# A change to a kernel

A Trainium2 kernel in Tile for eight cores. Each change is traced through the code before it is run; then its result is given, and at the end why.

## The inputs

From the reference program:

~~~python
D_MODEL = 1024
BATCH = 1
SEQ = 2048
DEPTH = 1
D_MIX = D_MODEL
D_CONV = D_MIX // 2
D_REC = D_MIX - D_CONV
CONV_WIDTH = 31
REC_EXPAND = 128
REC_HEADS = D_REC // REC_EXPAND
REC_DK = REC_EXPAND
REC_DV = D_REC // REC_HEADS
CHUNK = 64
D_IN = 2 * D_CONV + 4 * D_REC
IN_SPLITS = (D_CONV, 2 * D_CONV, 2 * D_CONV + D_REC, 2 * D_CONV + 2 * D_REC, 2 * D_CONV + 3 * D_REC)
N_GROUPS = 4
EXPERTS_PER_GROUP = 8
N_EXPERTS = N_GROUPS * EXPERTS_PER_GROUP
TOP_K = 2
D_EXPERT = D_MODEL // 4
EXPERT_BLOCK = 128
EPS = 1e-6
kernel_name = "hybrid_conv_hgrn2_hmoe_adaln"
_drawn_inputs = setup_float32
def setup_float32(seed: int = 0) -> dict:
    key = jax.random.key(0)
    ks = jax.random.split(key, 24)
    nrm = jax.random.normal
    f32 = jnp.float32
    L, D = DEPTH, D_MODEL
    return {
        "x": nrm(ks[0], (BATCH, SEQ, D), f32),
        "c": nrm(ks[1], (BATCH, D), f32),
        "w_ada": nrm(ks[2], (L, D, 6 * D), f32) * (0.5 * D ** -0.5),
        "b_ada": nrm(ks[3], (L, 6 * D), f32) * 0.01,
        "g_pre_mix": 1.0 + 0.01 * nrm(ks[4], (L, D), f32),
        "g_post_mix": 1.0 + 0.01 * nrm(ks[5], (L, D), f32),
        "w_in": nrm(ks[6], (L, D, D_IN), f32) * D ** -0.5,
        "dw_kernel": nrm(ks[7], (L, CONV_WIDTH, D_CONV), f32) * CONV_WIDTH ** -0.5,
        "dw_bias": nrm(ks[8], (L, D_CONV), f32) * 0.01,
        "conv_ln_gain": 1.0 + 0.01 * nrm(ks[9], (L, D_CONV), f32),
        "conv_ln_bias": nrm(ks[10], (L, D_CONV), f32) * 0.01,
        "lb_logits": nrm(ks[11], (L + 1, D_REC), f32) * 0.1,
        "rec_norm_gain": 1.0 + 0.01 * nrm(ks[12], (L, REC_DV), f32),
        "w_out": nrm(ks[13], (L, D_MIX, D), f32) * D_MIX ** -0.5,
        "g_pre_ffn": 1.0 + 0.01 * nrm(ks[14], (L, D), f32),
        "g_post_ffn": 1.0 + 0.01 * nrm(ks[15], (L, D), f32),
        "w_router_group": nrm(ks[16], (L, D, N_GROUPS), f32) * D ** -0.5,
        "b_router_group": nrm(ks[17], (L, N_GROUPS), f32) * 0.01,
        "w_router_expert": nrm(ks[18], (L, D, N_EXPERTS), f32) * D ** -0.5,
        "b_router_expert": nrm(ks[19], (L, N_EXPERTS), f32) * 0.01,
        "w_gate": nrm(ks[20], (L, N_EXPERTS, D, D_EXPERT), f32) * D ** -0.5,
        "w_up": nrm(ks[21], (L, N_EXPERTS, D, D_EXPERT), f32) * D ** -0.5,
        "w_down": nrm(ks[22], (L, N_EXPERTS, D_EXPERT, D), f32) * D_EXPERT ** -0.5,
    }
def setup_float32(seed=0):
    import zlib
    import numpy as np
    out = dict(_drawn_inputs(seed))
    spreads = {}
    factors = {'g_post_mix': 3.306,
     'dw_bias': 2.996,
     'conv_ln_gain': 3.862,
     'conv_ln_bias': 3.623,
     'lb_logits': 3.434,
     'rec_norm_gain': 3.389,
     'g_post_ffn': 8.0,
     'b_router_expert': 2.958}
    for name, (base, spread) in spreads.items():
        noise = np.random.default_rng([zlib.crc32(name.encode()), seed]).standard_normal(out[name].shape)
        drawn = base * np.exp(spread * noise) if base else spread * noise
        out[name] = __import__('jax').numpy.asarray(drawn.astype(out[name].dtype))
    for name, factor in factors.items():
        out[name] = (out[name] * factor).astype(out[name].dtype)
    return out
def setup_inputs():
    return {k: jnp.asarray(v).astype(jnp.bfloat16) for k, v in setup_float32(0).items()}
~~~

## The kernel

This version passes the check below. Parts that the changes do not touch are left out, as marked.

~~~python
import numpy as np
from contextlib import ExitStack
import concourse.bass as bass
from concourse.libnrt import PhysicalAddress, logical_to_physical_core_id
from concourse.replica_groups import get_dma_mask_from_physical
from concourse.kernels.custom_comms.operand import DstId, remote_transfer
from concourse import mybir
A = mybir.AluOpType
AF = mybir.ActivationFunctionType
AX = mybir.AxisListType
ET = mybir.EngineType
f32, f32r, f16, bf, i32, u32 = (
    mybir.dt.float32, mybir.dt.float32r, mybir.dt.float16,
    mybir.dt.bfloat16, mybir.dt.int32, mybir.dt.uint32,
)
G8 = [list(range(8))]
NB = 19
NBU = 9
EPS = 1e-6
DBG = None
def input_shard_spec():
    c = ("core_a", "core_b", "hbm")
    return {"w_ada": (None, None, c), "b_ada": (None, c)}
def kernel(tc, ins, outs):
    nc = tc.nc
    V, S, PE, GP, SY = nc.vector, nc.scalar, nc.tensor, nc.gpsimd, nc.sync
    def dbg(name, ap, dt=f32):
        if DBG is not None:
            DBG(nc, name, ap, dt)
# ... lines 30 to 49 left out
    pid = nc.sync.partition_id()
    with ExitStack() as es:
        cp = es.enter_context(tc.sbuf_pool(name="cp", bufs=1))
        dp = es.enter_context(tc.tile_pool(name="dp", bufs=1, space=bass.MemoryType.DRAM))
        psA = es.enter_context(tc.psum_pool(name="psA", bufs=4))
        psB = es.enter_context(tc.psum_pool(name="psB", bufs=4))
        def pA(shape=(128, 512), dt=f32):
            return psA.tile(list(shape), dt, name="pa")
        def pB(shape=(128, 512), dt=f32):
            return psB.tile(list(shape), dt, name="pb")
        S.preload_act_table_set("natural_log_exp_and_others")
        ct_ = cp.tile([128, const_np.shape[1]], f32, name="const_t")
        core = cp.tile([128, 24], f32, name="core_t")
        W = cp.tile([128, 6, 8, 512], bf, name="W")
        hall = dp.tile([2, 8, 128, 1024], bf, name="hall")
        Z = nc.dram_tensor("Zret", [2048, 1024], bf)
        Rb = [dp.tile([8, 128, 1024], bf, name=f"Rb{a}") for a in range(2)]
        rowd = dp.tile([4096], f32, name="rowd")
        u_d = [dp.tile([2, 128, 592], f16, name=f"u_d{i}") for i in range(2)]
        rowc = cp.tile([8, 128], bf, name="rowc")
        rowa = cp.tile([22, 128], bf, name="rowa")
        rowt = cp.tile([37, 128], bf, name="rowt")
        def flat(n):
            src = ins[n]
            return src[tuple(slice(None) for _ in src.shape)].flatten().rearrange("(k p) -> k p", p=128)
        rp_ = es.enter_context(tc.sbuf_pool(name="rp_", bufs=1))
        mx = es.enter_context(ExitStack())
        mp = mx.enter_context(tc.sbuf_pool(name="mp", bufs=1))
        p1s = ExitStack()
        xo = mp.tile([128, 2, 1024], bf, name="xo")
        p1 = p1s.enter_context(tc.sbuf_pool(name="p1", bufs=1))
        wada = p1.tile([128, 8, 768], bf, name="wada")
        xh = p1.tile([32, 1024], bf, name="xh")
        SY.dma_start(out=rowc[:], in_=flat("c"))
        SY.dma_start(out=xh[:], in_=ins["x"][0, bass.ds(((pid + 7) % 8) * 256 + 224, 32), :])
        SY.dma_start(out=xo[:], in_=ins["x"][0, bass.ds(pid * 256, 256), :].rearrange("(a p) c -> p a c", p=128))
        S.dma_start(out=ct_[:], in_=const_d[:, :])
# ... lines 87 to 89 left out
        S.dma_start(out=rowa[0:6, :], in_=flat("b_ada"))
        S.dma_start(out=rowa[6:14, :], in_=flat("g_pre_mix"))
        S.dma_start(out=rowa[14:22, :], in_=flat("lb_logits"))
        wi_src = ins["w_in"][0].rearrange("(k p) n -> p k n", p=128)
        def load_w(eng, sl):
            i = (3, 4, 0, 1, 2, 5)[sl]
            eng.dma_start(out=W[:, sl], in_=wi_src[:, :, i * 512:(i + 1) * 512])
        load_w(SY, 0)
        SY.dma_start(out=core[:], in_=core_d[bass.ds(pid, 1), :].partition_broadcast(128))
        wF, wI, wCV, wCG, wQ, wG = (W[:, i] for i in range(6))
        dwr = p1.tile([8, 4, 512], bf, name="dwr")
        V.memset(dwr[:], 0.0)
        GP.dma_start(out=dwr[0:7], in_=ins["dw_kernel"][0, 0:28, :].rearrange("(g j) c -> g j c", j=4))
        GP.dma_start(out=dwr[7:8, 0:3], in_=ins["dw_kernel"][0, 28:31, :].rearrange("(g j) c -> g j c", j=3))
# ... lines 104 to 109 left out
        wr = cp.tile([128, 8, 36], bf, name="wr")
        brow = cp.tile([128, 36], bf, name="brow")
        GP.dma_start(out=wr[:, :, 0:4], in_=ins["w_router_group"][0].rearrange("(k p) n -> p k n", p=128))
        GP.dma_start(out=wr[:, :, 4:36], in_=ins["w_router_expert"][0].rearrange("(k p) n -> p k n", p=128))
        GP.dma_start(out=brow[:, 0:4], in_=ins["b_router_group"][0:1, :].partition_broadcast(128))
        GP.dma_start(out=brow[:, 4:36], in_=ins["b_router_expert"][0:1, :].partition_broadcast(128))
        ident, causal, upper, iota = (ct_[:, i * 128:(i + 1) * 128] for i in range(4))
        tokid, reset16, tlc, repm = ct_[:, 512:528], ct_[:, 528:592], ct_[:, 592:594], ct_[:, 594:626]
        ident_b = cp.tile([128, 128], bf, name="ident_b")
        V.tensor_copy(ident_b[:], ident)
        eps_t = cp.tile([128, 1], f32, name="eps_t")
        V.memset(eps_t[:], EPS)
        ones_r = cp.tile([128, 2, 128], f32r, name="ones_r")
        ones_f = cp.tile([128, 2, 128], f32, name="ones_f")
        V.memset(ones_f[:, 0, :], 1.0 / 512.0)
        V.memset(ones_f[:, 1, :], 1.0 / 128.0)
        V.tensor_copy(ones_r[:], ones_f[:])
        def rstd_of(out, in_, scale):
            S.activation(out, in_, AF.Ln, bias=eps_t[:, 0:1], scale=scale)
            S.activation(out, out, AF.Exp, scale=-0.5)
        def sigmoid(out, in_, scale=-1.0, bias=0.0):
            S.activation(out, in_, AF.Exp, scale=scale, bias=bias)
            S.activation(out, out, AF.Ln, bias=1.0)
            S.activation(out, out, AF.Exp, scale=-1.0)
        mods = cp.tile([128, 8, 6], f32, name="mods")
        x2 = cp.tile([128, 2, 1024], f32, name="x2")
        W32 = cp.tile([128, 2, 4, 8], f32, name="W32")
        sel32 = cp.tile([128, 2, 4, 8], f32, name="sel32")
        cps_ = pA([128, 8], bf)
        PE.transpose(cps_[:], rowc[:], ident_b[0:8, 0:8])
        cv_ = p1.tile([128, 8], f32, name="cv_")
        V.tensor_copy(cv_[:], cps_[:])
        cnd = p1.tile([128, 8], f32, name="cnd")
        sigmoid(cnd[:], cv_[:])
        V.tensor_mul(cnd[:], cnd[:], cv_[:])
        chl = p1.tile([128, 8, 2], f16, name="chl")
# ... lines 146 to 153 left out
        vec = cp.tile([128, 2, 37], f32, name="vec")
        V.tensor_copy(vec[:, 0, 0:22], va_ps[:])
        def vc(n, k):
            j, o_ = off[n]
            return vec[:, j, o_:o_ + k]
        mo_l = p1.tile([128, 6], f32, name="mo_l")
        V.tensor_add(mo_l[:], mo_ps[:, :, 0], vc("b_ada", 6))
        V.tensor_add(mo_l[:], mo_l[:], mo_ps[:, :, 1])
        def gate_w(sl):
            V.tensor_copy(W[0:1, sl, 0, 0:1], mods[0:1, 0, 0:1])
# ... lines 164 to 169 left out
        ss = mp.tile([128, 3], f32, name="ss")
        junk = p1.tile([128, 1024], bf, name="junk")
# ... lines 172 to 176 left out
        xnT = p1.tile([128, 8, 288], f32, name="xnT")
        xn = [p1.tile([128, 1024], f32, name=f"xn{a}") for a in range(2)]
        xnh = p1.tile([32, 1024], f32, name="xnh")
# ... lines 180 to 189 left out
        a1 = mp.tile([128, 8], f32, name="a1")
        V.scalar_tensor_tensor(a1[:], mf[:, 8:16], 1.0, vc("g_pre_mix", 8), A.add, A.mult)
        hT = mp.tile([128, 2, 8, 288], f16, name="hT")
# ... lines 193 to 195 left out
        for k in range(8):
            V.tensor_sub(hT[:, 1, k, :], xnT[:, k, :], hT[:, 0, k, :])
        def proj(out, w, c0, halo=False):
            for j in range(2):
                for k in range(8):
                    PE.matmul(out, w[:, k, c0:c0 + 128], hT[:, j, k, (0 if halo else 32):288],
                              start=(k == 0 and j == 0), stop=(k == 7 and j == 1))
        dwr2 = p1.tile([8, 16, 4, 32], bf, name="dwr2")
# ... lines 204 to 207 left out
        dwc = mp.tile([128, 16, 8], f32, name="dwc")
        S.copy(dwc[:], dw_ps[:])
        wst = mp.tile([128, 16, 8, 32], bf, name="wst")
        lbv = mp.tile([128, 4], f32, name="lbv")
        oml = mp.tile([128, 4], f32, name="oml")
        noml = mp.tile([128, 4], f32, name="noml")
# ... lines 214 to 218 left out
        msk = mp.tile([128, 512], f32, name="msk")
# ... lines 220 to 222 left out
        p2 = mx.enter_context(tc.sbuf_pool(name="p2", bufs=1))
        tw = mx.enter_context(tc.sbuf_pool(name="tw", bufs=2))
        def big(nm, dt=f32, tag=None):
            return p2.tile([128, 4, 256], dt, name=nm, tag=tag or nm)
        def two(t, j):
            return t[:, 2 * j:2 * j + 2, :].rearrange("p h c -> p (h c)")
        def ch(ap):
            return ap.rearrange("p (n c) -> p n c", c=64)
        eb, ki, ke = big("eb"), big("ki"), big("ke")
        aL = mp.tile([128, 4, 4], f32, name="aL")
        for hp in range(2):
# ... lines 234 to 236 left out
            e1 = tw.tile([128, 512], f32, name="e1")
            sigmoid(e1[:], pf[:])
            lf = tw.tile([128, 512], f32, name="lf")
            kk_ = two(ki, hp)
            for j in range(2):
                h = 2 * hp + j
                sl = slice(j * 256, (j + 1) * 256)
                S.activation(lf[:, sl], e1[:, sl], AF.Ln, scale=oml[:, h:h + 1], bias=lbv[:, h:h + 1])
                V.tensor_scalar(kk_[:, sl], e1[:, sl], noml[:, h:h + 1], oml[:, h:h + 1], A.mult, A.add)
            bt = tw.tile([128, 512], f32, name="bt")
            V.tensor_tensor_scan(bt[:], msk[:], lf[:], 0.0, A.mult, A.add)
            ebp = two(eb, hp)
            S.activation(ebp, bt[:], AF.Exp)
            S.activation(bt[:], bt[:], AF.Exp, scale=-1.0)
            V.tensor_mul(kk_, kk_, bt[:])
            V.tensor_copy(aL[:, 2 * hp:2 * hp + 2, :].rearrange("p h n -> p (h n)"), ch(ebp)[:, :, 63])
            V.tensor_mul(ch(two(ke, hp)), ch(kk_), ch(ebp)[:, :, 63:64].to_broadcast([128, 8, 64]))
        vv = p2.tile([128, 2, 512], f32, name="vv")
        for a in range(2):
            pi = pA()
            for j in range(2):
                for k in range(8):
                    PE.matmul(pi[:], hT[:, j, k, 32 + a * 128:160 + a * 128], wI[:, k, :],
                              start=(k == 0 and j == 0), stop=(k == 7 and j == 1))
            S.copy(vv[:, a, :], pi[:])
        wo_src = ins["w_out"][0].rearrange("(k p) n -> p k n", p=128)
        for i in range(2):
            SY.dma_start(out=W[:, i], in_=wo_src[:, :, i * 512:(i + 1) * 512])
        wo = [W[:, 0], W[:, 1]]
        for t in range(16):
            GP.tensor_mul(wst[:, t], dwc[:, t].unsqueeze(2).to_broadcast([128, 8, 32]),
                          repm.unsqueeze(1).to_broadcast([128, 8, 32]))
        u = mp.tile([128, 4, 2, 296], f16, name="u")
        V.memset(u[:, :, :, 288:296], 0.0)
        urep = [p2.tile([128, 8, 588], f16, name=f"urep{i}") for i in range(2)]
        def conv_in(T):
            pg, pv = pA(), pA()
            proj(pg[:, 0:288], wCG, T * 128, True)
            proj(pv[:, 0:288], wCV, T * 128, True)
            e = tw.tile([128, 512], f32, name="e1")
            sigmoid(e[:, 0:288], pg[:, 0:288])
            V.tensor_mul(e[:, 0:288], pv[:, 0:288], e[:, 0:288])
            V.tensor_scalar_mul(e[:, 0:32], e[:, 0:32], core[:, 0:1])
            V.tensor_copy(u[:, T, 0, 0:288], e[:, 0:288])
            V.tensor_sub(u[:, T, 1, 0:288], e[:, 0:288], u[:, T, 0, 0:288])
            if T % 2:
                i = T // 2
                SY.dma_start(out=u_d[i][:].rearrange("t p s -> p t s"), in_=u[:, T - 1:T + 1].rearrange("p t h s -> p t (h s)"))
                for j in range(4):
                    SY.dma_start(out=urep[i][32 * j:32 * j + 32], in_=u_d[i][:].rearrange("t (q c) s -> c (t q) s", q=4)[:, :, j:j + 588])
        cA = mp.tile([128, 4, 5], f32, name="cA")
        cAx = mp.tile([128, 2, 8], f32, name="cAx")
        keT = p2.tile([128, 2, 4, 128], f32, name="keT")
        L = [p2.tile([128, 4, 128], f32, name=f"L{n}") for n in range(3)]
        pay = p2.tile([128, 516], f32, name="pay")
        L.append(pay[:, 0:512].rearrange("p (h e) -> p h e", h=4))
        def states():
# ... lines 294 to 298 left out
            for a in range(2):
                tp = pB()
                for h in range(4):
                    PE.transpose(tp[:, h * 128:(h + 1) * 128], ke[:, h, a * 128:(a + 1) * 128], ident)
                S.copy(keT[:, a, :, :].rearrange("p h d -> p (h d)"), tp[:])
            for n in range(4):
                cps = pB()
                a, r0 = n // 2, (n % 2) * 64
                for h in range(4):
                    PE.matmul(cps[:, h * 128:(h + 1) * 128], keT[r0:r0 + 64, a, h, :], vv[r0:r0 + 64, a, h * 128:(h + 1) * 128],
                              start=True, stop=True)
                cv = cps[:].rearrange("p (h e) -> p h e", h=4)
                if n == 0:
                    S.copy(L[0][:], cv)
                else:
                    for h in range(4):
                        V.scalar_tensor_tensor(L[n][:, h, :], L[n - 1][:, h, :], aL[:, h, n:n + 1], cv[:, h, :], A.mult, A.add)
        conv_in(0)
        states()
        evs = p2.tile([128, 8, 516], f32, name="evs")
        with tc.collective(replica_groups=G8, shared_outs=[evs[:]], sems=1) as cc:
            inc = cc.remote_dma_broadcast_einops(evs[:], pay[:], remote_sem=cc.sems[0], repeat="R p c -> S p R c")
            cc.wait_inc(cc.sems[0], inc, acquire=[evs[:]])
        vt_ps = pB([128, 37], bf)
        PE.transpose(vt_ps[:], rowt[:], ident_b[0:37, 0:37])
        V.tensor_copy(vec[:, 1, :], vt_ps[:])
        cols = cp.tile([128, 4, 8], f32, name="cols")
        V.tensor_mul(cols[:, 0, :], mf[:, 16:24], vc("g_post_mix", 8))
        V.scalar_tensor_tensor(cols[:, 1, :], mf[:, 32:40], 1.0, vc("g_pre_ffn", 8), A.add, A.mult)
        V.tensor_copy(cols[:, 2, :], mf[:, 24:32])
        V.tensor_mul(cols[:, 3, :], mf[:, 40:48], vc("g_post_ffn", 8))
        rp = pB([32, 128])
        PE.transpose(rp[:], cols[:].rearrange("p a k -> p (a k)"), ident)
        rs = mp.tile([32, 128], f32, name="rs")
        V.tensor_copy(rs[:], rp[:])
        SY.dma_start(out=rowd[:].rearrange("(k p) -> k p", p=128), in_=rs[:])
        def rowbc(pool, i, **kw):
            t = pool.tile([128, 1024], f32, name=f"rowb{i}", **kw)
            SY.dma_start(out=t[:], in_=rowd[i * 1024:(i + 1) * 1024].unsqueeze(0).partition_broadcast(128))
            return t
        for T in range(1, 4):
            conv_in(T)
        qd = big("qd")
        for hp in range(2):
            pq = pA()
            for j in range(2):
                proj(pq[:, j * 256:(j + 1) * 256], wQ, (2 * hp + j) * 128)
            e1 = tw.tile([128, 512], f32, name="e1")
            sigmoid(e1[:], pq[:])
            V.tensor_mul(e1[:], pq[:], e1[:])
            V.tensor_mul(two(qd, hp), e1[:], two(eb, hp))
        gs = big("gs")
        for hp in range(2):
            pg = pA()
            for j in range(2):
                proj(pg[:, j * 256:(j + 1) * 256], wG, (2 * hp + j) * 128)
            e1 = tw.tile([128, 512], f32, name="e1")
            sigmoid(e1[:], pg[:])
            V.scalar_tensor_tensor(two(gs, hp), pg[:], vc("rec_norm_gain", 1), e1[:], A.mult, A.mult)
        for g in range(4):
            for nm, o0 in (("w_gate", 0), ("w_up", 256)):
                SY.dma_start(out=W[:, 2 + g, :, o0:o0 + 256],
                             in_=ins[nm][0, bass.ds(pid + 8 * g, 1), :, :].rearrange("o (k p) n -> p (o k) n", p=128))
        v = big("v")
        vr = big("vr", f32r)
        sq = big("sq", f32r)
        for T in range(4):
            cps = pA()
            for g in range(8):
                for hl in range(2):
                    for q in range(4):
                        c0 = hl * 296 + 2 + 4 * g
                        PE.matmul(cps[32 * q:32 * q + 32, 0:256], wst[:, 4 * T + q, g, :],
                                  urep[T // 2][:, (T % 2) * 4 + q, c0:c0 + 256],
                                  start=(g == 0 and hl == 0), stop=(g == 7 and hl == 1),
                                  tile_position=(0, 32 * q), skip_group_check=True)
            db = vc("dw_bias", 4)[:, T:T + 1]
            S.activation(v[:, T, :], cps[:, 0:256], AF.Identity, bias=db)
            S.activation(sq[:, T, :], cps[:, 0:256], AF.Square, bias=db)
            V.tensor_scalar_add(vr[:, T, :], cps[:, 0:256], db)
        yT = mp.tile([128, 2, 8, 256], f16, name="yT")
        st = pB()
        for T in range(4):
            PE.matmul(st[:, 0:256], ones_r[:, 0, :], vr[:, T, :], start=(T == 0), stop=(T == 3), skip_group_check=True)
        for T in range(4):
            PE.matmul(st[:, 256:512], ones_r[:, 0, :], sq[:, T, :], start=False, stop=(T == 3), skip_group_check=True)
        mean = p2.tile([128, 256], f32, name="mean")
        var = p2.tile([128, 256], f32, name="var")
        V.tensor_copy(mean[:], st[:, 0:256])
        V.tensor_mul(var[:], mean[:], mean[:])
        V.tensor_sub(var[:], st[:, 256:512], var[:])
        V.tensor_scalar_max(var[:], var[:], 0.0)
        rstd_of(var[:], var[:], 1.0)
        yc = big("yc", tag="sq")
        for T in range(4):
            (GP if T % 2 else V).tensor_sub(v[:, T, :], v[:, T, :], mean[:])
        for j in range(2):
            for T in (2 * j, 2 * j + 1):
                V.tensor_mul(v[:, T, :], v[:, T, :], var[:])
                V.tensor_scalar(v[:, T, :], v[:, T, :], vc("conv_ln_gain", 4)[:, T:T + 1], vc("conv_ln_bias", 4)[:, T:T + 1], A.mult, A.add)
            sigmoid(two(yc, j), two(v, j))
            V.tensor_mul(two(v, j), two(v, j), two(yc, j))
            yh = yT[:, 0, 2 * j:2 * j + 2, :].rearrange("p h c -> p (h c)")
            S.copy(yh, two(v, j))
            GP.tensor_sub(yT[:, 1, 2 * j:2 * j + 2, :].rearrange("p h c -> p (h c)"), two(v, j), yh)
        Am = p2.tile([128, 2, 4, 128], f32, name="Am", tag="keT")
        for a in range(2):
            sp = pA()
            for h in range(4):
                PE.matmul(sp[:, h * 128:(h + 1) * 128], ki[:, h, a * 128:(a + 1) * 128], qd[:, h, a * 128:(a + 1) * 128],
                          start=True, stop=True)
            V.tensor_mul(Am[:, a, :, :], sp[:].rearrange("p (h c) -> p h c", h=4),
                         causal.unsqueeze(1).to_broadcast([128, 4, 128]))
        qd2 = big("qd2", tag="ke")
        for hp in range(2):
            GP.tensor_mul(ch(two(qd2, hp)), ch(two(qd, hp)),
                          cAx[:, hp].unsqueeze(2).to_broadcast([128, 8, 64]))
        Am_ = mp.tile([128, 8, 4], f32, name="Am_")
        V.tensor_mul(Am_[:], evs[:, :, 512:516], core[:, 1:9].unsqueeze(2).to_broadcast([128, 8, 4]))
        V.tensor_add(Am_[:], Am_[:], core[:, 9:17].unsqueeze(2).to_broadcast([128, 8, 4]))
        cf = mp.tile([128, 8, 4], f32, name="cf")
        V.memset(cf[:, 6, :], 1.0)
        for r in range(5, -1, -1):
            V.tensor_mul(cf[:, r, :], cf[:, r + 1, :], Am_[:, r + 1, :])
        V.tensor_mul(cf[:, 0:7], cf[:, 0:7], core[:, 1:8].unsqueeze(2).to_broadcast([128, 7, 4]))
        Sf = p2.tile([128, 4, 128], f32, name="Sf")
        for h in range(4):
            V.tensor_scalar_mul(Sf[:, h, :], evs[:, 0, h * 128:(h + 1) * 128], cf[:, 0, h:h + 1])
            for r in range(1, 7):
                V.scalar_tensor_tensor(Sf[:, h, :], evs[:, r, h * 128:(h + 1) * 128], cf[:, r, h:h + 1], Sf[:, h, :], A.mult, A.add)
        po = [pB(), pB()]
        for h in range(4):
            ob = po[h // 2][:, (h % 2) * 256:(h % 2) * 256 + 256]
            for a in range(2):
                PE.matmul(ob[:, a * 128:(a + 1) * 128], vv[:, a, h * 128:(h + 1) * 128], Am[:, a, h, :],
                          start=(h % 2 == 0 and a == 0), stop=False, skip_group_check=True)
            for n in range(1, 4):
                PE.matmul(ob[:, n * 64:(n + 1) * 64], L[n - 1][:, h, :], qd[:, h, n * 64:(n + 1) * 64],
                          start=False, stop=False, skip_group_check=True)
            PE.matmul(ob, Sf[:, h, :], qd2[:, h, :], start=False, stop=True, skip_group_check=True)
        rows = [rowbc(p2, 0, tag="eb"), rowbc(p2, 1, tag="qd"), rowbc(p2, 2, tag="vv")]
        zt = mp.tile([128, 256], bf, name="zt")
        V.tensor_scalar(zt[:], mean[:], 0.0, 0.0, A.max, A.min)
        for a in range(8):
            SY.dma_start(out=Z[a * 256:(a + 1) * 256, :].rearrange("(p a) (k c) -> p (a k) c", p=128, c=256), in_=zt[:].unsqueeze(1).to_broadcast([128, 8, 256]))
        osq = big("osq", f32r, tag="vr")
        orr = big("orr", tag="ki")
        for j in range(2):
            S.activation(two(osq, j), po[j][:], AF.Square)
            rp = pA()
            PE.matmul(rp[:], ones_r[:, 1, :], two(osq, j), start=True, stop=True)
            rstd_of(two(orr, j), rp[:], 1.0)
        for j in range(2):
            ov = two(orr, j)
            V.tensor_mul(ov, ov, po[j][:])
            V.tensor_mul(ov, ov, two(gs, j))
            yh = yT[:, 0, 4 + 2 * j:6 + 2 * j, :].rearrange("p h c -> p (h c)")
            S.copy(yh, ov)
            V.tensor_sub(yT[:, 1, 4 + 2 * j:6 + 2 * j, :].rearrange("p h c -> p (h c)"), ov, yh)
        h2b = cp.tile([128, 2, 1024], bf, name="h2b")
        st2 = cp.tile([128, 2, 4], f32, name="st2")
        lgt = cp.tile([128, 2, 36], f32, name="lgt")
        wra = mp.tile([128, 8, 36], f32, name="wra")
        wrf = mp.tile([128, 8, 36], f32, name="wrf")
        GP.tensor_copy(wrf[:], wr[:])
        GP.tensor_mul(wra[:], wrf[:], cols[:, 1, :].unsqueeze(2).to_broadcast([128, 8, 36]))
        cb = cp.tile([128, 36], f32, name="cb")
        cbp = pA([128, 36])
        for k in range(8):
            PE.matmul(cbp[:], cols[:, 2, k:k + 1].to_broadcast([128, 128]), wrf[:, k, :], start=(k == 0), stop=(k == 7))
        V.tensor_add(cb[:], cbp[:], brow[:])
        py = [[pB(), pB()], [pB(), pB()]]
        def wout(a, ks, first, last):
            for i in range(2):
                for k in ks:
                    for j in range(2):
                        PE.matmul(py[a][i][:], yT[:, j, k, a * 128:(a + 1) * 128], wo[i][:, k, :],
                                  start=(first and k == ks[0] and j == 0), stop=(last and k == ks[-1] and j == 1))
        junk2 = p2.tile([128, 1024], bf, name="junk2", tag="L0")
        def post(a):
            for i in range(2):
                S.activation(junk2[:, 0:512], py[a][i][:], AF.Square, accum_out=st2[:, a, i:i + 1])
            V.tensor_add(st2[:, a, 2:3], st2[:, a, 0:1], st2[:, a, 1:2])
            rstd_of(st2[:, a, 2:3], st2[:, a, 2:3], 1.0 / 1024.0)
            for i in range(2):
                sl = slice(i * 512, (i + 1) * 512)
                V.scalar_tensor_tensor(x2[:, a, sl], py[a][i][:], st2[:, a, 2:3], rows[0][:, sl], A.mult, A.mult)
                V.tensor_add(x2[:, a, sl], x2[:, a, sl], xo[:, a, sl])
            S.activation(junk2[:], x2[:, a, :], AF.Square, accum_out=st2[:, a, 3:4])
            rstd_of(st2[:, a, 3:4], st2[:, a, 3:4], 1.0 / 1024.0)
        def router(a):
            xT = p2.tile([128, 8, 128], f32, name=f"x2T{a}", tag=("ke", "gs")[a])
            for j in range(2):
                tp = pA()
                for k in range(4):
                    PE.transpose(tp[:, k * 128:(k + 1) * 128], x2[:, a, (4 * j + k) * 128:(4 * j + k + 1) * 128], ident)
                (S.copy if j else V.tensor_copy)(xT[:, 4 * j:4 * j + 4, :].rearrange("p k t -> p (k t)"), tp[:])
            lp = pA([128, 36])
            for k in range(8):
                PE.matmul(lp[:], xT[:, k, :], wra[:, k, :], start=(k == 0), stop=(k == 7))
            V.scalar_tensor_tensor(lgt[:, a, :], lp[:], st2[:, a, 3:4], cb[:], A.mult, A.add)
        def h2(a):
            h2t = p2.tile([128, 1024], f32, name="h2t", tag="ki")
            GP.tensor_mul(h2t[:], x2[:, a, :], rows[1][:])
            V.scalar_tensor_tensor(h2b[:, a, :], h2t[:], st2[:, a, 3:4], rows[2][:], A.mult, A.add)
        wout(0, list(range(8)), True, True)
        post(0)
        wout(1, list(range(8)), True, True)
        ep = None
        def t_(shape, nm, dt=f32):
            return rp_.tile(list(shape), dt, name=nm)
        Mr = t_([128, 8, 8], "Mr")
        with tc.collective(replica_groups=G8, shared_outs=[hall[0], hall[1], Mr[:]], sems=3) as cc:
            h2(0)
            inc0 = cc.remote_dma_broadcast_einops(hall[0], h2b[:, 0, :], remote_sem=cc.sems[0], repeat="R p c -> S R p c")
# ... lines 514 to 517 left out
            gm = t_([128, 2], "gm")
            V.tensor_reduce(gm[:], gl, AX.X, A.max)
            ge = t_([128, 2, 4], "ge")
            V.tensor_sub(ge[:], gl, gm[:].unsqueeze(2).to_broadcast([128, 2, 4]))
            gsel = t_([128, 2, 4], "gsel")
            V.tensor_single_scalar(gsel[:], ge[:], 0.0, A.is_ge)
            S.activation(ge[:], ge[:], AF.Exp)
            gp = t_([128, 2], "gp")
            V.tensor_reduce(gp[:], ge[:], AX.X, A.add)
            V.tensor_scalar(gsel[:], gsel[:], 2e30, -1e30, A.mult, A.add)
            el = t_([128, 2, 4, 8], "el")
            V.tensor_tensor(el[:], lgt[:, :, 4:36].rearrange("p a (g e) -> p a g e", g=4),
                            gsel[:].unsqueeze(3).to_broadcast([128, 2, 4, 8]), A.min)
            e3 = el[:].rearrange("p a g e -> p a (g e)")
            m1 = t_([128, 2, 2], "m1")
            V.tensor_reduce(m1[:, :, 0], e3, AX.X, A.max)
            d1 = t_([128, 2, 32], "d1")
            V.tensor_sub(d1[:], e3, m1[:, :, 0:1].to_broadcast([128, 2, 32]))
            d2 = t_([128, 2, 32], "d2")
            V.tensor_single_scalar(d2[:], d1[:], 0.0, A.is_ge)
            V.scalar_tensor_tensor(d2[:], d2[:], -2e30, d1[:], A.mult, A.add)
            V.tensor_reduce(m1[:, :, 1], d2[:], AX.X, A.max)
            s3 = sel32[:].rearrange("p a g e -> p a (g e)")
            V.tensor_tensor(s3, d1[:], m1[:, :, 1:2].to_broadcast([128, 2, 32]), A.is_ge)
            S.activation(d1[:], d1[:], AF.Exp)
            den = t_([128, 2], "den")
# ... lines 544 to 547 left out
            w3 = W32[:].rearrange("p a g e -> p a (g e)")
            V.tensor_mul(d1[:], d1[:], den[:].unsqueeze(2).to_broadcast([128, 2, 32]))
            V.tensor_scalar_max(d1[:], d1[:], 1e-30)
            V.tensor_mul(w3, d1[:], s3)
# ... lines 552 to 565 left out
        def t_(shape, nm, dt=f32):
            return ep.tile(list(shape), dt, name=nm)
        wdn = W[:, 0:2].rearrange("p s k n -> p (s k n)").rearrange("p (e k n) -> p e k n", e=4, k=2)
        V.tensor_copy(W[0:1, 0, 0, 0:1], Mr[0:1, 0, 0:1])
        for g in range(4):
            SY.dma_start(out=wdn[:, g, :, :],
                         in_=ins["w_down"][0, bass.ds(pid + 8 * g, 1), :, :].rearrange("o (k p) n -> p (o k) n", p=128))
        row3 = rowbc(ep, 3)
        M = Mr[:].rearrange("p r (a g) -> p (r a) g", a=2)
        Mk = t_([128, 4, 16], "Mk")
        V.tensor_single_scalar(Mk[:].rearrange("p g t -> p t g"), M, 0.0, A.is_gt)
        rt = t_([128, 4], "rt")
        V.tensor_reduce(rt[:], Mk[:], AX.X, A.add)
        ones1 = t_([128, 128], "ones1")
        V.memset(ones1[:], 1.0)
        pp = pA([128, 8])
        PE.matmul(pp[:, 0:4], upper, rt[:], start=True, stop=True)
        PE.matmul(pp[:, 4:8], ones1[:], rt[:], start=True, stop=True)
        sc = t_([128, 4, 16], "sc")
        V.tensor_tensor_scan(sc[:].rearrange("p g t -> p (g t)"), reset16, Mk[:].rearrange("p g t -> p (g t)"), 0.0, A.mult, A.add)
        cnt = t_([128, 4, 16], "cnt")
        tb = t_([128, 16], "tb")
# ... lines 588 to 627 left out
        slot = t_([128, 2, NB], "slot")
# ... lines 629 to 645 left out
        def gather(b, st):
            st["xg"] = xgp.tile([128, 1024], bf, name="xg")
            GP.indirect_dma_start(out=st["xg"][:], out_offset=None, in_=hrows,
                                  in_offset=bass.IndirectOffsetOnAxis(ap=gidx[:, b:b + 1].bitcast(u32), axis=0))
        def stA(b, st):
            st["ev"] = nc.values_load(ebi[0:1, b:b + 1], engines=(ET.PE,), min_val=0, max_val=3)
            tp = pA([128, 8, 128], bf)
            for k in range(8):
                PE.transpose(tp[:, k, :], st["xg"][:, k * 128:(k + 1) * 128], ident_b[:])
            st["xgT"] = ew.tile([128, 8, 128], bf, name="xgT")
            V.tensor_copy(st["xgT"][:], tp[:])
        def stB(b, st):
            gu = pB()
            for k in range(8):
                PE.matmul(gu[:], st["xgT"][:, k, :], W[:, 2:6][:, bass.ds(st["ev"], 1), k, :].rearrange("p o n -> p (o n)"),
                          start=(k == 0), stop=(k == 7))
            eg = ew.tile([128, 256], f32, name="eg")
            sigmoid(eg[:], gu[:, 0:256])
            V.scalar_tensor_tensor(eg[:], gu[:, 0:256], slot[:, 1, b:b + 1], eg[:], A.mult, A.mult)
            st["hb"] = ew.tile([128, 256], bf, name="hb")
            V.tensor_mul(st["hb"][:], gu[:, 256:512], eg[:])
        def stC(b, st):
            tp2 = pA([128, 2, 128], bf)
            for k in range(2):
                PE.transpose(tp2[:, k, :], st["hb"][:, k * 128:(k + 1) * 128], ident_b[:])
            st["hbT"] = ew.tile([128, 2, 128], bf, name="hbT")
            V.tensor_copy(st["hbT"][:], tp2[:])
        def stD(b, st):
            yb = ew.tile([128, 1024], bf, name="yb")
            for i in range(2):
                yp = pB()
                for k in range(2):
                    PE.matmul(yp[:], st["hbT"][:, k, :], wdn[:, bass.ds(st["ev"], 1), k, i * 512:(i + 1) * 512].rearrange("p o n -> p (o n)"),
                              start=(k == 0), stop=(k == 1))
                S.copy(yb[:, i * 512:(i + 1) * 512], yp[:])
            w = GP.indirect_dma_start(out=Z[:, :], out_offset=bass.IndirectOffsetOnAxis(ap=sidx[:, b:b + 1].bitcast(u32), axis=0),
                                      in_=yb[:], in_offset=None, bounds_check=2047, oob_is_err=False)
            for o in scat:
                tc.declare_no_dep(w.ins, o.ins, reason="the blocks' rows are distinct")
            if b < NBU:
                scat.append(w)
        xgp = es.enter_context(tc.sbuf_pool(name="xgp", bufs=8))
        def run(bs):
            sts = [dict() for _ in bs]
            for b, st in zip(bs, sts):
                gather(b, st)
            n = len(bs)
            for s_ in range(-1, n + 2):
                for d, f in ((1, stA), (0, stB), (-1, stC), (-2, stD)):
                    if 0 <= s_ + d < n:
                        f(bs[s_ + d], sts[s_ + d])
        run(list(range(NBU)))
        with tc.If(nbv > NBU):
            run([NBU, NBU + 1])
        with tc.If(nbv > NBU + 2):
            run(list(range(NBU + 2, NB)))
        s8 = t_([128, 2, 8], "s8")
        V.tensor_reduce(s8[:], sel32[:].rearrange("p a g e -> p a e g"), AX.X, A.add)
        c8 = t_([128, 2, 8], "c8")
        cc_f = t_([128, 2, 2], "ccf")
        V.tensor_mul(c8[:], s8[:], iota[:, 0:8].unsqueeze(1).to_broadcast([128, 2, 8]))
        V.tensor_reduce(cc_f[:, 0, :], c8[:], AX.X, A.max)
        rev = t_([128, 8], "rev")
        V.tensor_scalar(rev[:], iota[:, 0:8], -1.0, 7.0, A.mult, A.add)
        V.tensor_mul(c8[:], s8[:], rev[:].unsqueeze(1).to_broadcast([128, 2, 8]))
        V.tensor_reduce(cc_f[:, 1, :], c8[:], AX.X, A.max)
        V.tensor_scalar(cc_f[:, 1, :], cc_f[:, 1, :], -1.0, 7.0, A.mult, A.add)
        ci = t_([128, 2, 2], "ci", i32)
        V.scalar_tensor_tensor(ci[:], cc_f[:], 128.0, tlc[:, 0:1].unsqueeze(1).to_broadcast([128, 2, 2]), A.mult, A.add)
        fin = t_([128, 2, 1024], "fin", bf)
        st3 = t_([128, 2], "st3")
        allf = [t_([128, 7, 1024], f"allf{a}", bf) for a in range(2)]
        def fetch(a):
            r_ = []
            for j in range(2):
                t = ew.tile([128, 1024], bf, name=f"rg{j}")
                GP.indirect_dma_start(out=t[:], out_offset=None, in_=Rb[a][:].rearrange("r t c -> (r t) c"),
                                      in_offset=bass.IndirectOffsetOnAxis(ap=ci[:, j, a:a + 1].bitcast(u32), axis=0))
                r_.append(t)
            return r_
        def combine(a, r_):
            ysum = ew.tile([128, 1024], f32, name="ysum")
            V.tensor_add(ysum[:], r_[0][:], r_[1][:])
            jk = ew.tile([128, 1024], bf, name="jk")
            S.activation(jk[:], ysum[:], AF.Square, accum_out=st3[:, a:a + 1])
            V.tensor_mul(ysum[:], ysum[:], row3[:])
            rstd_of(st3[:, a:a + 1], st3[:, a:a + 1], 1.0 / 1024.0)
            V.scalar_tensor_tensor(fin[:, a, :], ysum[:], st3[:, a:a + 1], x2[:, a, :], A.mult, A.add)
        def to_rank0(cc, a):
            for arm in tc.SwitchCoreId([ET.Pool], n=128):
                r = arm.logical % 8
                pa0 = PhysicalAddress.from_phys(logical_to_physical_core_id(arm.logical - r, 0))
                if r:
                    mask = get_dma_mask_from_physical(arm.pa.phys, pa0.phys)
                    cc.remote_dma_fused([remote_transfer(
                        dst_ids=[DstId(rid=pa0.rid, pnc=pa0.pnc)], dma_engine_mask=mask,
                        remote_sem=cc.sems[2 + a].sem, src=fin[:, a, :], dst=allf[a][:, r - 1, :])])
                else:
                    tot = 0
                    for q in range(1, 8):
                        paq = PhysicalAddress.from_phys(logical_to_physical_core_id(arm.logical + q, 0))
                        tot += get_dma_mask_from_physical(paq.phys, pa0.phys).bit_count()
                    cc.wait_inc(cc.sems[2 + a], tot, acquire=[allf[a][:]])
        cidi = t_([128, 1], "cidi", i32)
        V.tensor_copy(cidi[:], core[:, 0:1])
        cid = nc.values_load(cidi[0:1, 0:1], min_val=0, max_val=1)
        ov_ = outs[0][0].rearrange("(r a p) c -> p r a c", a=2, p=128)
        with tc.collective(replica_groups=G8, shared_outs=[Rb[0][:], Rb[1][:], allf[0][:], allf[1][:]], sems=4) as cc:
            incs = [cc.remote_dma_broadcast_einops(Rb[a][:], Z[a * 1024:(a + 1) * 1024, :], remote_sem=cc.sems[a],
                                                   rearrange="R (S t) c -> S R t c") for a in range(2)]
            got = []
            for a in range(2):
                cc.wait_inc(cc.sems[a], incs[a], acquire=[Rb[a][:]])
                got.append(fetch(a))
            for a in range(2):
                combine(a, got[a])
                to_rank0(cc, a)
        with tc.If(cid < 1):
            for a in range(2):
                SY.dma_start(out=ov_[:, 0, a, :], in_=fin[:, a, :])
                SY.dma_start(out=ov_[:, 1:8, a, :], in_=allf[a][:])
~~~

## The check

Each version is built for the chip and then run in the instruction-level simulator with its race detector on. The run must end, and the outputs must be finite and agree with the reference within bounds. A version can fail by a data race, a semaphore race, a deadlock, NaN or inf, wrong values, a read of memory that it has not written, or a refusal by the build. The simulator fills memory that was never written with NaN and refuses most reads of bytes that still belong to an earlier tile. Tile gives a tile its slot at its first write; tiles of one tag take their slots in the order in which the code first writes them, while other ready work may be reordered; a deadlock over slots is found when the kernel is built.

## Change 1, to the kernel above

~~~diff
--- before.py
+++ after.py
@@ -327,6 +327,16 @@
         V.scalar_tensor_tensor(cols[:, 1, :], mf[:, 32:40], 1.0, vc("g_pre_ffn", 8), A.add, A.mult)
         V.tensor_copy(cols[:, 2, :], mf[:, 24:32])
         V.tensor_mul(cols[:, 3, :], mf[:, 40:48], vc("g_post_ffn", 8))
+        colh = mp.tile([128, 2, 8], f16, name="colh")
+        V.tensor_copy(colh[:, 0, :], cols[:, 2, :])
+        V.tensor_sub(colh[:, 1, :], cols[:, 2, :], colh[:, 0, :])
+        cb = cp.tile([128, 36], f32, name="cb")
+        cbp = pB([128, 36])
+        for k in range(8):
+            for j in range(2):
+                PE.matmul(cbp[:], colh[:, j, k:k + 1].to_broadcast([128, 128]), wr[:, k, :],
+                          start=(k == 0 and j == 0), stop=(k == 7 and j == 1))
+        V.tensor_add(cb[:], cbp[:], brow[:])
         rp = pB([32, 128])
         PE.transpose(rp[:], cols[:].rearrange("p a k -> p (a k)"), ident)
         rs = mp.tile([32, 128], f32, name="rs")
@@ -347,60 +357,6 @@
             sigmoid(e1[:], pq[:])
             V.tensor_mul(e1[:], pq[:], e1[:])
             V.tensor_mul(two(qd, hp), e1[:], two(eb, hp))
-        gs = big("gs")
-        for hp in range(2):
-            pg = pA()
-            for j in range(2):
-                proj(pg[:, j * 256:(j + 1) * 256], wG, (2 * hp + j) * 128)
-            e1 = tw.tile([128, 512], f32, name="e1")
-            sigmoid(e1[:], pg[:])
-            V.scalar_tensor_tensor(two(gs, hp), pg[:], vc("rec_norm_gain", 1), e1[:], A.mult, A.mult)
-        for g in range(4):
-            for nm, o0 in (("w_gate", 0), ("w_up", 256)):
-                SY.dma_start(out=W[:, 2 + g, :, o0:o0 + 256],
-                             in_=ins[nm][0, bass.ds(pid + 8 * g, 1), :, :].rearrange("o (k p) n -> p (o k) n", p=128))
-        v = big("v")
-        vr = big("vr", f32r)
-        sq = big("sq", f32r)
-        for T in range(4):
-            cps = pA()
-            for g in range(8):
-                for hl in range(2):
-                    for q in range(4):
-                        c0 = hl * 296 + 2 + 4 * g
-                        PE.matmul(cps[32 * q:32 * q + 32, 0:256], wst[:, 4 * T + q, g, :],
-                                  urep[T // 2][:, (T % 2) * 4 + q, c0:c0 + 256],
-                                  start=(g == 0 and hl == 0), stop=(g == 7 and hl == 1),
-                                  tile_position=(0, 32 * q), skip_group_check=True)
-            db = vc("dw_bias", 4)[:, T:T + 1]
-            S.activation(v[:, T, :], cps[:, 0:256], AF.Identity, bias=db)
-            S.activation(sq[:, T, :], cps[:, 0:256], AF.Square, bias=db)
-            V.tensor_scalar_add(vr[:, T, :], cps[:, 0:256], db)
-        yT = mp.tile([128, 2, 8, 256], f16, name="yT")
-        st = pB()
-        for T in range(4):
-            PE.matmul(st[:, 0:256], ones_r[:, 0, :], vr[:, T, :], start=(T == 0), stop=(T == 3), skip_group_check=True)
-        for T in range(4):
-            PE.matmul(st[:, 256:512], ones_r[:, 0, :], sq[:, T, :], start=False, stop=(T == 3), skip_group_check=True)
-        mean = p2.tile([128, 256], f32, name="mean")
-        var = p2.tile([128, 256], f32, name="var")
-        V.tensor_copy(mean[:], st[:, 0:256])
-        V.tensor_mul(var[:], mean[:], mean[:])
-        V.tensor_sub(var[:], st[:, 256:512], var[:])
-        V.tensor_scalar_max(var[:], var[:], 0.0)
-        rstd_of(var[:], var[:], 1.0)
-        yc = big("yc", tag="sq")
-        for T in range(4):
-            (GP if T % 2 else V).tensor_sub(v[:, T, :], v[:, T, :], mean[:])
-        for j in range(2):
-            for T in (2 * j, 2 * j + 1):
-                V.tensor_mul(v[:, T, :], v[:, T, :], var[:])
-                V.tensor_scalar(v[:, T, :], v[:, T, :], vc("conv_ln_gain", 4)[:, T:T + 1], vc("conv_ln_bias", 4)[:, T:T + 1], A.mult, A.add)
-            sigmoid(two(yc, j), two(v, j))
-            V.tensor_mul(two(v, j), two(v, j), two(yc, j))
-            yh = yT[:, 0, 2 * j:2 * j + 2, :].rearrange("p h c -> p (h c)")
-            S.copy(yh, two(v, j))
-            GP.tensor_sub(yT[:, 1, 2 * j:2 * j + 2, :].rearrange("p h c -> p (h c)"), two(v, j), yh)
         Am = p2.tile([128, 2, 4, 128], f32, name="Am", tag="keT")
         for a in range(2):
             sp = pA()
@@ -436,11 +392,35 @@
                 PE.matmul(ob[:, n * 64:(n + 1) * 64], L[n - 1][:, h, :], qd[:, h, n * 64:(n + 1) * 64],
                           start=False, stop=False, skip_group_check=True)
             PE.matmul(ob, Sf[:, h, :], qd2[:, h, :], start=False, stop=True, skip_group_check=True)
-        rows = [rowbc(p2, 0, tag="eb"), rowbc(p2, 1, tag="qd"), rowbc(p2, 2, tag="vv")]
-        zt = mp.tile([128, 256], bf, name="zt")
-        V.tensor_scalar(zt[:], mean[:], 0.0, 0.0, A.max, A.min)
-        for a in range(8):
-            SY.dma_start(out=Z[a * 256:(a + 1) * 256, :].rearrange("(p a) (k c) -> p (a k) c", p=128, c=256), in_=zt[:].unsqueeze(1).to_broadcast([128, 8, 256]))
+        v = big("v")
+        vr = big("vr", f32r)
+        sq = big("sq", f32r)
+        for T in range(4):
+            cps = pA()
+            for g in range(8):
+                for hl in range(2):
+                    for q in range(4):
+                        c0 = hl * 296 + 2 + 4 * g
+                        PE.matmul(cps[32 * q:32 * q + 32, 0:256], wst[:, 4 * T + q, g, :],
+                                  urep[T // 2][:, (T % 2) * 4 + q, c0:c0 + 256],
+                                  start=(g == 0 and hl == 0), stop=(g == 7 and hl == 1),
+                                  tile_position=(0, 32 * q), skip_group_check=True)
+            db = vc("dw_bias", 4)[:, T:T + 1]
+            S.activation(v[:, T, :], cps[:, 0:256], AF.Identity, bias=db)
+            S.activation(sq[:, T, :], cps[:, 0:256], AF.Square, bias=db)
+            V.tensor_scalar_add(vr[:, T, :], cps[:, 0:256], db)
+        gs = big("gs")
+        for hp in range(2):
+            pg = pA()
+            for j in range(2):
+                proj(pg[:, j * 256:(j + 1) * 256], wG, (2 * hp + j) * 128)
+            e1 = tw.tile([128, 512], f32, name="e1")
+            sigmoid(e1[:], pg[:])
+            V.scalar_tensor_tensor(two(gs, hp), pg[:], vc("rec_norm_gain", 1), e1[:], A.mult, A.mult)
+        for g in range(4):
+            for nm, o0 in (("w_gate", 0), ("w_up", 256)):
+                SY.dma_start(out=W[:, 2 + g, :, o0:o0 + 256],
+                             in_=ins[nm][0, bass.ds(pid + 8 * g, 1), :, :].rearrange("o (k p) n -> p (o k) n", p=128))
         osq = big("osq", f32r, tag="vr")
         orr = big("orr", tag="ki")
         for j in range(2):
@@ -448,6 +428,36 @@
             rp = pA()
             PE.matmul(rp[:], ones_r[:, 1, :], two(osq, j), start=True, stop=True)
             rstd_of(two(orr, j), rp[:], 1.0)
+        yT = mp.tile([128, 2, 8, 256], f16, name="yT")
+        st = pA()
+        for T in range(4):
+            PE.matmul(st[:, 0:256], ones_r[:, 0, :], vr[:, T, :], start=(T == 0), stop=(T == 3), skip_group_check=True)
+        for T in range(4):
+            PE.matmul(st[:, 256:512], ones_r[:, 0, :], sq[:, T, :], start=False, stop=(T == 3), skip_group_check=True)
+        mean = p2.tile([128, 256], f32, name="mean")
+        var = p2.tile([128, 256], f32, name="var")
+        V.tensor_copy(mean[:], st[:, 0:256])
+        V.tensor_mul(var[:], mean[:], mean[:])
+        V.tensor_sub(var[:], st[:, 256:512], var[:])
+        V.tensor_scalar_max(var[:], var[:], 0.0)
+        rstd_of(var[:], var[:], 1.0)
+        yc = big("yc", tag="sq")
+        for T in range(4):
+            (GP if T % 2 else V).tensor_sub(v[:, T, :], v[:, T, :], mean[:])
+        for j in range(2):
+            for T in (2 * j, 2 * j + 1):
+                V.tensor_mul(v[:, T, :], v[:, T, :], var[:])
+                V.tensor_scalar(v[:, T, :], v[:, T, :], vc("conv_ln_gain", 4)[:, T:T + 1], vc("conv_ln_bias", 4)[:, T:T + 1], A.mult, A.add)
+            sigmoid(two(yc, j), two(v, j))
+            V.tensor_mul(two(v, j), two(v, j), two(yc, j))
+            yh = yT[:, 0, 2 * j:2 * j + 2, :].rearrange("p h c -> p (h c)")
+            S.copy(yh, two(v, j))
+            GP.tensor_sub(yT[:, 1, 2 * j:2 * j + 2, :].rearrange("p h c -> p (h c)"), two(v, j), yh)
+        rows = [rowbc(p2, 0, tag="eb"), rowbc(p2, 1, tag="qd"), rowbc(p2, 2, tag="vv")]
+        zt = mp.tile([128, 256], bf, name="zt")
+        V.tensor_scalar(zt[:], mean[:], 0.0, 0.0, A.max, A.min)
+        for a in range(8):
+            SY.dma_start(out=Z[a * 256:(a + 1) * 256, :].rearrange("(p a) (k c) -> p (a k) c", p=128, c=256), in_=zt[:].unsqueeze(1).to_broadcast([128, 8, 256]))
         for j in range(2):
             ov = two(orr, j)
             V.tensor_mul(ov, ov, po[j][:])
@@ -462,11 +472,6 @@
         wrf = mp.tile([128, 8, 36], f32, name="wrf")
         GP.tensor_copy(wrf[:], wr[:])
         GP.tensor_mul(wra[:], wrf[:], cols[:, 1, :].unsqueeze(2).to_broadcast([128, 8, 36]))
-        cb = cp.tile([128, 36], f32, name="cb")
-        cbp = pA([128, 36])
-        for k in range(8):
-            PE.matmul(cbp[:], cols[:, 2, k:k + 1].to_broadcast([128, 128]), wrf[:, k, :], start=(k == 0), stop=(k == 7))
-        V.tensor_add(cb[:], cbp[:], brow[:])
         py = [[pB(), pB()], [pB(), pB()]]
         def wout(a, ks, first, last):
             for i in range(2):
@@ -501,7 +506,8 @@
             h2t = p2.tile([128, 1024], f32, name="h2t", tag="ki")
             GP.tensor_mul(h2t[:], x2[:, a, :], rows[1][:])
             V.scalar_tensor_tensor(h2b[:, a, :], h2t[:], st2[:, a, 3:4], rows[2][:], A.mult, A.add)
-        wout(0, list(range(8)), True, True)
+        wout(0, list(range(4)), True, False)
+        wout(0, list(range(4, 8)), False, True)
         post(0)
         wout(1, list(range(8)), True, True)
         ep = None
@@ -759,8 +765,8 @@
                 got.append(fetch(a))
             for a in range(2):
                 combine(a, got[a])
+            for a in range(2):
                 to_rank0(cc, a)
-        with tc.If(cid < 1):
-            for a in range(2):
-                SY.dma_start(out=ov_[:, 0, a, :], in_=fin[:, a, :])
-                SY.dma_start(out=ov_[:, 1:8, a, :], in_=allf[a][:])
+                with tc.If(cid < 1):
+                    SY.dma_start(out=ov_[:, 0, a, :], in_=fin[:, a, :])
+                    SY.dma_start(out=ov_[:, 1:8, a, :], in_=allf[a][:])
~~~

### Trace

1. The diff in order, without judgement.
   - Hunk 1 adds `colh` (`mp`, f16, 32 bytes per partition). It moves `cb`/`cbp` up, with `cbp` now `pB([128, 36])` and 16 matmuls of f16 `colh` against bf16 `wr`.
   - Hunk 2 removes the `gs` projection, the gate/up loads into `W[:, 2 + g]`, the convolution (`v`, `vr`, `sq`) and its layer norm (`yT`, `st`, `mean`, `var`, `yc`) from before `Am`.
   - Hunk 3 puts the convolution, `gs` and the weight loads after the `po` matmuls, and removes `rows`, `zt` and the `Z` fill there.
   - Hunk 4 puts `yT`, `st` (now `pA()`), the layer norm, `rows`, `zt` and the `Z` fill after the `osq`/`rp` loop.
   - Hunk 5 drops the old `cb` code.
   - Hunk 6 splits `wout(0, ...)` into k 0..3 and k 4..7.
   - Hunk 7 sends in a second loop and moves the output `tc.If` inside the collective, once per `a`.

2. Hunk 1, operands. Is f16 against bf16 legal? `proj` already multiplies bf16 `w` by f16 `hT`; here the roles are swapped, and both remain 2-byte operands. The stationary operand is a `[128, 1]` column with step 0. The Trainium skill's TensorE page gives fast weight load for column steps from -1,023 to 1,024, so step 0 lies inside that range. `colh[:, 0]` is written before `colh[:, 1]` and both before the matmuls. `wr` and `brow` are loaded by the `GP.dma_start` lines far above. Group flags: start at k=0, j=0; stop at k=7, j=1; one group over 36 columns of one bank. Hi plus lo f16 keeps about 22 bits of `cols[:, 2, :]`. Nothing fails here.

3. Hunk 1, PSUM. `cbp` takes one "pb" slot between `vt_ps` and `rp`. Its only reader is `V.tensor_add(cb[:], cbp[:], brow[:])`, which waits on nothing later, so the slot frees.

4. Hunks 2 and 3, moved reads. `Am` needs `ki`, `qd` and `causal`; `po` needs `vv`, `Am`, `L`, `Sf`, `qd2`; none comes from the moved blocks. `gs` is first read at `V.tensor_mul(ov, ov, two(gs, j))`, still later. The weight loads overwrite slices 2 to 5 (`wCV`, `wCG`, `wQ`, `wG`); the last reader, `proj(..., wG, ...)`, stays ahead of them in code, so the tracked dependency holds. `zt` reads `mean`, which is written earlier in hunk 4.

5. Pool `p2` has `bufs=1`, so each tag is one slot. Shared tags, in the new order of first write:
   - "keT": `keT`, then `Am`. `keT`'s readers are in `states`, earlier (its body is partly left out).
   - "ke": `ke`, `qd2`, `x2T0`. In order.
   - "eb", "qd", "vv": the `rowbc` tiles come after the last reads of `eb`, `qd` and `vv` by the `po` block.
   - "sq": `sq`, then `yc`. `sq` is read by the second `st` loop, before `yc`.
   - "vr": `vr`, then `osq`. This one needs running by hand.

6. Tag "vr". Before the change the order was: `vr` written, `st` matmuls read `vr`, then `osq = big("osq", f32r, tag="vr")`. Now the code order is:
   - `V.tensor_scalar_add(vr[:, T, :], cps[:, 0:256], db)` for T = 0..3;
   - `S.activation(two(osq, j), po[j][:], AF.Square)`, the first write of `osq`;
   - `PE.matmul(rp[:], ones_r[:, 1, :], two(osq, j), ...)`;
   - `st = pA()` and `PE.matmul(st[:, 0:256], ones_r[:, 0, :], vr[:, T, :], ...)`, still reading `vr`.

   A tile's release depends on all its accessors, so the single 4096-byte-per-partition slot frees only after the T=3 `st` matmul. `osq`'s first write must wait for that release.

7. Question: could the scheduler just place the `st` matmuls ahead of the `osq` write? They do not read `osq`, `rp` or `orr`; their data inputs are `ones_r` and `vr`, both ready. Other ready work may be reordered, so data alone would allow it. The remaining constraint is where `st` gets its PSUM slot.

8. `st` is now `pA()`, which makes tiles named "pa" in `psA`, one tag with four slots. First writes in code order from the convolution on: `cps` T=0, 1, 2, 3; `pg` hp=0, 1; `rp` j=0; `rp` j=1; `st`. Tiles of one tag are first written in code order, so `st` cannot be first written before `rp` j=0 and j=1. A free slot among the four does not help, since the order within the tag is what holds `st` back.

9. Closing the chain for j=0:
   - `osq` first write waits for the release of `vr`;
   - the release of `vr` waits for the `st` matmuls T = 0..3;
   - the first `st` matmul waits for the first write of `rp` j=0 (tag "pa" order);
   - the `rp` j=0 matmul reads `two(osq, 0)`, so it waits for the `osq` write.

   This is a cycle with no exit. With `st` in "pb", as before, it would have followed only the `po` tiles in its tag, and step 7's reordering would have been open; moving it to `pA()` shuts that. The cycle does not depend on timing, core or data.

10. Could it surface as a read of stale bytes instead? That would need `osq` to take the slot while `vr` still has a pending reader, but the release includes the `st` readers, so the slot is never handed over. A slot deadlock is found when the kernel is built, ahead of any simulated access.

11. Hunk 6. `py[0][0]` and `py[0][1]` are first written in the k 0..3 call, with start at k=0, j=0 and stop only at k=7, j=1. The two banks hold one open group each, so no second start clears bits in between. `po` holds two "pb" slots and `py[0]` the other two; `py[1]` waits for `po`, whose readers are the `ov` multiplies, earlier in code. No cycle there.

12. Hunk 7. Each `a` now runs `to_rank0(cc, a)` and then the `If`. The reads of `allf[a]` follow `cc.wait_inc(..., acquire=[allf[a][:]])` on core 0; `fin[:, a, :]` is written by `combine`. The other cores send without waiting on core 0's output, so core 0's a=0 stores cannot block the a=1 sends. The Trainium skill does not say how an `If` inside a collective is treated; no fault is shown by the printed lines.

13. Weighing. The only fault found is the slot cycle through tags "vr" and "pa" in steps 6 to 9; it is certain on every schedule and met at build time, before any race or value could be seen. The forecast is a deadlock over slots, reported when the kernel is built.

Verdict before the run: it deadlocks (chance of passing: 4 in 100).

### Result

The version deadlocked.

~~~text
concourse.bass_interp.DeadlockException: Deadlock detected!
Tile osq_1339 (needed by I-1341, InstActivation from kernel.py::427) is waiting for a slot of tag 'vr' of pool 'p2' (bufs=1); all of that tag's slots are held by vr_980.
If the tiles on a line above must be live at the same time, raise bufs= for their tag or give some of them another tag.
Core 0, ins I-1343, InstMatmult from kernel.py::429 deadlocked waiting for instruction I-1341, InstActivation from kernel.py::427 to complete in instruction I-1343
Core 0, ins I-1344, InstActivation from kernel.py::128 deadlocked waiting for instruction I-1343, InstMatmult from kernel.py::429 to complete in instruction I-1344
Core 0, ins I-1345, InstActivation from kernel.py::129 deadlocked waiting for instruction I-1344, InstActivation from kernel.py::128 to complete in instruction I-1345
Core 0, ins I-1348, InstMatmult from kernel.py::429 deadlocked waiting for instruction I-1346, InstActivation from kernel.py::427 to complete in instruction I-1348
Core 0, ins I-1348, InstMatmult from kernel.py::429 deadlocked waiting for instruction I-1343, InstMatmult from kernel.py::429 to start in instruction I-1348
Core 0, ins I-1349, InstActivation from kernel.py::128 deadlocked waiting for instruction I-1348, InstMatmult from kernel.py::429 to complete in instruction I-1349
Core 0, ins I-1350, InstActivation from kernel.py::129 deadlocked waiting for instruction I-1349, InstActivation from kernel.py::128 to complete in instruction I-1350
Core 0, ins I-1353, InstMatmult from kernel.py::434 deadlocked waiting for instruction I-1348, InstMatmult from kernel.py::429 to start in instruction I-1353
Core 0, ins I-1354, InstMatmult from kernel.py::434 deadlocked waiting for instruct
~~~

## Trying a fix

Steps 6 to 9 found this fault. The message ties `osq_1339` to the "vr" slot held by `vr_980`; I-1343 and I-1348 are the `rp` matmuls, and I-1353, an `st` matmul, waits for I-1348 to start. The message is cut after I-1354. The repair must give `osq` a slot free of later readers: "keT".

~~~diff
--- before.py
+++ after.py
@@ -422,5 +422,5 @@
                 SY.dma_start(out=W[:, 2 + g, :, o0:o0 + 256],
                              in_=ins[nm][0, bass.ds(pid + 8 * g, 1), :, :].rearrange("o (k p) n -> p (o k) n", p=128))
-        osq = big("osq", f32r, tag="vr")
+        osq = big("osq", f32r, tag="keT")
         orr = big("orr", tag="ki")
         for j in range(2):
~~~

`Am`, the last holder of "keT", is read only by the `po` matmuls, which `osq` needs anyway. Both tiles take 4096 bytes per partition, so the pool does not grow, and f32r already shares a tag with f32 in "sq". The `rp` matmuls can then run, `st` follows them, and `vr` is released normally. The remaining risk is a fault the deadlock hid, chiefly the `If` inside the collective; it looks sound, so passing is likelier than not. Chance of passing: 80 in 100.

The patched version passed the check.

The run confirms that the build gets past the slot wait and that the outputs pass in the simulator; the patched version was not run on a chip. The patch cures the fault: `osq` takes a slot whose last reader, the `po` block, it needs anyway. It keeps every hunk and gives up nothing that the code shows. The try's "must" is too strict: writing `osq` after both `st` loops, as the code did before the change, would also meet the rule. No hunk was tested alone, so the `If` of hunk 7 is shown only together with the rest.

## Why change 1 failed

The deciding rule is that a slot passes on only when every access of its holder is done; it is a rule of Tile, and pool `p2` has `bufs=1`, which leaves "vr" a single slot. Before the change the order of the code protected these lines: both `st` loops stood ahead of `osq`'s first write, so `vr` had no later reader. After it, `osq` waits for the `st` matmuls that read `vr`, `st` waits in tag "pa" for the first writes of both `rp` tiles, and those `rp` matmuls read `osq`.

On a chip. The build stops while the instructions are being ordered, so no program exists and nothing reaches a chip.

The trace in hindsight. The forecast was right; steps 6 to 9 decided it. Step 5 is false in part: "the last reads of `eb`, `qd` and `vv` by the `po` block". The `po` block reads no `eb`; its last read is `V.tensor_mul(two(qd, hp), e1[:], two(eb, hp))`. The ordering that the step concluded still holds. The step's list of shared tags also leaves out "ki", "gs" and "L0". Step 11 is false in part where it says of `po`: "whose readers are the `ov` multiplies". `S.activation(two(osq, j), po[j][:], AF.Square)` reads `po` too, so in the unpatched version `po` is itself held up by the cycle.

Step 7's question is answered in step 8 by the order within "pa"; the claim in step 9 that `st` left in "pb" would leave the reordering open was not run. Step 5's "keT" line rests on `states`, partly left out. The patched version keeps hunks 6 and 7, so step 11's conclusion holds in its run, and the doubt of step 12 closes for this simulator.

To carry over. When a block is moved ahead of another and its tile reuses a one-slot tag, list the old tile's remaining readers after the move. Then check whether anything those readers wait for needs the tile that now waits. The order within the tag of their output tile counts: here `st` queues behind `rp`, whose first write reads `osq`.
